# A change to a kernel

A Trainium2 kernel in raw Bass. Each change is traced through the code before it is run; then its result is given, and at the end why.

## The inputs

From the reference program:

~~~python
D_MODEL = 1024
BATCH = 1
SEQ = 512
DEPTH = 1
NORM_EPS = 1e-6
NEG_INF = -1e30
TOP_BONUS = 1e9
NUM_BUCKETS = 32
T5_MAX_DISTANCE = 128
NSA_HEADS = 8
NSA_KV_GROUPS = 2
NSA_HEAD_DIM = 64
CMP_LEN = 32
CMP_STRIDE = 16
SEL_BLOCK = 64
SEL_TOPK = 16
WINDOW = 512
NSA_Q_BLOCK = 128
NSA_WIDTH = NSA_HEADS * NSA_HEAD_DIM
NSA_KV_WIDTH = NSA_KV_GROUPS * NSA_HEAD_DIM
N_NSA_BRANCH = 3
GLA_HEADS = 4
GLA_KEY_DIM = 64
GLA_VAL_DIM = 128
GLA_GATE_RANK = 16
GLA_GATE_TAU = 16.0
GLA_CHUNK = 64
MOBA_HEADS = 8
MOBA_HEAD_DIM = 64
MOBA_BLOCK = 256
MOBA_TOPK = 3
MOBA_Q_BLOCK = 32
MOBA_WIDTH = MOBA_HEADS * MOBA_HEAD_DIM
N_BRANCHES = 3
FFN_HIDDEN = ((8 * D_MODEL + 3 * 256 - 1) // (3 * 256)) * 256
D_IN = sum(SPLIT_SIZES)
kernel_name = 'hybrid_nsa_gla_moba_block'
_drawn_inputs = setup_inputs
def setup_inputs(seed: int = 0) -> dict:
    key = jax.random.key(seed)
    ks = jax.random.split(key, 22)
    L, dk = DEPTH, NSA_HEAD_DIM
    def nrm(k, shape, scale):
        return jax.random.normal(k, shape, jnp.float32) * scale
    return {
        'x': nrm(ks[0], (BATCH, SEQ, D_MODEL), 1.0),
        'rel_bias': nrm(ks[1], (NUM_BUCKETS, NSA_HEADS + MOBA_HEADS), 0.2),
        'norm_mix_pre': 1.0 + nrm(ks[2], (L, D_MODEL), 0.02),
        'norm_mix_post': 1.0 + nrm(ks[3], (L, D_MODEL), 0.02),
        'norm_ffn_pre': 1.0 + nrm(ks[4], (L, D_MODEL), 0.02),
        'norm_ffn_post': 1.0 + nrm(ks[5], (L, D_MODEL), 0.02),
        'w_in': nrm(ks[6], (L, D_MODEL, D_IN), D_MODEL ** -0.5),
        'nsa_pe_k': nrm(ks[7], (L, CMP_LEN, dk), 0.1),
        'nsa_pe_v': nrm(ks[8], (L, CMP_LEN, dk), 0.1),
        'nsa_cmp_k_w1': nrm(ks[9], (L, CMP_LEN * dk, dk), (CMP_LEN * dk) ** -0.5),
        'nsa_cmp_k_w2': nrm(ks[10], (L, dk, dk), dk ** -0.5),
        'nsa_cmp_v_w1': nrm(ks[11], (L, CMP_LEN * dk, dk), (CMP_LEN * dk) ** -0.5),
        'nsa_cmp_v_w2': nrm(ks[12], (L, dk, dk), dk ** -0.5),
        'gla_gate_w2': nrm(ks[13], (L, GLA_GATE_RANK, GLA_HEADS * GLA_KEY_DIM), GLA_GATE_RANK ** -0.5),
        'gla_gate_b': nrm(ks[14], (L, GLA_HEADS * GLA_KEY_DIM), 0.1),
        'gla_norm': 1.0 + nrm(ks[15], (L, GLA_VAL_DIM), 0.02),
        'w_branch_a': nrm(ks[16], (L, NSA_WIDTH, D_MODEL), NSA_WIDTH ** -0.5),
        'w_branch_b': nrm(ks[17], (L, GLA_HEADS * GLA_VAL_DIM, D_MODEL), (GLA_HEADS * GLA_VAL_DIM) ** -0.5),
        'w_branch_c': nrm(ks[18], (L, MOBA_WIDTH, D_MODEL), MOBA_WIDTH ** -0.5),
        'w_out': nrm(ks[19], (L, D_MODEL, D_MODEL), D_MODEL ** -0.5),
        'w_ffn_in': nrm(ks[20], (L, D_MODEL, 2 * FFN_HIDDEN), D_MODEL ** -0.5),
        'w_ffn_out': nrm(ks[21], (L, FFN_HIDDEN, D_MODEL), FFN_HIDDEN ** -0.5),
    }
def setup_inputs(seed=0):
    import zlib
    import numpy as np
    out = dict(_drawn_inputs(seed))
    spreads = {}
    factors = {'norm_mix_post': 3.635,
     'norm_ffn_pre': 3.462,
     'norm_ffn_post': 16.234,
     'nsa_pe_k': 34.768,
     'gla_norm': 3.809,
     'rel_bias': 2.716,
     'nsa_pe_v': 4.48}
    for name, (base, spread) in spreads.items():
        noise = np.random.default_rng([zlib.crc32(name.encode()), seed]).standard_normal(out[name].shape)
        drawn = base * np.exp(spread * noise) if base else spread * noise
        out[name] = jnp.asarray(drawn.astype(out[name].dtype))
    for name, factor in factors.items():
        out[name] = (out[name] * factor).astype(out[name].dtype)
    return out
~~~

## The kernel

This version passes the check below. Parts that the changes do not touch are left out, as marked.

~~~python
from contextlib import ExitStack
import numpy as np
import concourse.bass as bass
from concourse import mybir
F32 = mybir.dt.float32
F32R = mybir.dt.float32r
BF16 = mybir.dt.bfloat16
U16 = mybir.dt.uint16
U8 = mybir.dt.uint8
ALU = mybir.AluOpType
ACT = mybir.ActivationFunctionType
AX = mybir.AxisListType
P = 128
SEQ, D = 512, 1024
NT = SEQ // P
KD = D // P
# ... lines 17 to 22 left out
A_Q, A_KC, A_VC, A_KS, A_VS, A_KW, A_VW, A_G = 0, 512, 640, 768, 896, 1024, 1152, 1280
B_Q, B_K, B_V, B_R, B_LR = 1304, 1560, 1816, 2328, 2840
C_Q, C_K, C_V, M_G = 2856, 3368, 3880, 4392
STRAIGHT = ([("ag", 0), ("blr", 0), ("bq", 0), ("bq", 1), ("bk", 0), ("bk", 1)]
# ... lines 27 to 29 left out
            + [("cq", j) for j in range(4)] + [("ck", j) for j in range(4)] + [("cv", j) for j in range(4)])
C_MERGE = len(STRAIGHT)
C_OUT = C_MERGE + 8 * 6
C_FIN = C_OUT + 8
C_FOUT = C_FIN + 2 * NF
# ... lines 35 to 46 stand in the diff
    for c, (kind, j) in enumerate(STRAIGHT):
        if kind in ("bv", "br", "nv", "cv"):
            continue
        if kind in ("w1k", "w1v") and j == 1:
            index[c] = n - 1
            continue
        index[c] = n
        n += 1
    return index
SINGLE = single_bank_chunks()
TM_USE = {"bv": 0, "br": 1, "ot": 2, "nv": 3, "cv": 4}
AUX = (["lrT", "z0", "z1", "bT0", "bT1"] + [f"lv{l}_{t}" for l in range(8) for t in range(NT)]
       + ["kd0", "kd1", "o0", "s0", "o1", "s1", "o2", "s2", "o3", "cmp"])
AUX_AT = {name: i for i, name in enumerate(AUX)}
NSA_UNITS = [(br, 4 * g + p, i) for p in range(4) for g in range(2) for i in range(NT) for br in ("s", "w")]
# ... lines 62 to 67 stand in the diff
        def sem(name):
            return ctx.enter_context(nc.semaphore(name))
        bank = [ctx.enter_context(nc.psum_tensor(f"bank{i}", [P, 512], F32)) for i in range(8)]
        def at(kib, name, shape, dt=F32):
            return nc.alloc_sbuf_tensor_at(name, shape, dt, offset=int(SBUF_BASE + kib * 1024))
# ... lines 73 to 78 left out
        ident = at(67, "ident", [P, P])
        tri = at(67.5, "tri", [P, P])
        lmask = at(106, "lmask", [P, 8, P], U16)
        gate = at(69, "gate", [P, NT, 24])
# ... lines 83 to 90 left out
        cmpb = at(108, "cmpb", [P, NT, 8, 32])
# ... lines 92 to 97 left out
        aqh = at(112, "aq_hi", [P, 4, SEQ], F32R)
        aql = at(120, "aq_lo", [P, 4, SEQ], F32R)
# ... lines 100 to 110 left out
        bT = at(192, "bT", [P, 1024])
        attnT = at(196, "attnT", [P, NT, 4, P])
# ... lines 113 to 148 stand in the diff
        silu = at(124, "silu", [P, 2, SEQ])
        small_in, onehot_in, mask_in, wpre_in = sem("small_in"), sem("onehot_in"), sem("mask_in"), sem("wpre_in")
        x_in = [sem(f"x_in{t}") for t in range(NT)]
        xr_in, posts_in, wfpost_in, stored = sem("xr_in"), sem("posts_in"), sem("wfpost_in"), sem("stored")
        w_in = [sem(f"w_in{s}") for s in range(RAW_SLOTS)]
        w_hi = sem("w_hi")
        w_lo_pool, w_lo_dve = sem("w_lo_pool"), sem("w_lo_dve")
        w_used = sem("w_used")
        const_ready, zeros_ready = sem("const_ready"), sem("zeros_ready")
        dchain = sem("dchain")
# ... lines 159 to 164 left out
        tm_free = [sem(f"tm_free{t}") for t in range(NT)]
        aux_done = sem("aux_done")
        aux_free = [sem("aux_free6"), sem("aux_free7")]
        gate_ready, pe_col = sem("gate_ready"), sem("pe_col")
        lr_ready, softplus, ls_ready = sem("lr_ready"), sem("softplus"), sem("ls_ready")
        e_ready, ex_ready, z_ready = sem("e_ready"), sem("ex_ready"), sem("z_ready")
        kd_ready, o_sq, o_ms, o_rstd = sem("kd_ready"), sem("o_sq"), sem("o_ms"), sem("o_rstd")
        state_ready, o_ready, ot_hi = sem("state_ready"), sem("o_ready"), sem("ot_hi")
        ot_full = sem("ot_full")
        hid_u, hid_e, hid_ready, cmp_ready = sem("hid_u"), sem("hid_e"), sem("hid_ready"), sem("cmp_ready")
# ... lines 175 to 183 stand in the diff
        n_hi, n_lo = sem("n_hi"), sem("n_lo")
        f_sig, f_free, a_hi, a_lo = sem("f_sig"), sem("f_free"), sem("a_hi"), sem("a_lo")
        z_full, z_sq, z_ms, z_rstd, out_ready = (sem("z_full"), sem("z_sq"), sem("z_ms"), sem("z_rstd"),
                                                 sem("out_ready"))
        pe_rows = sem("pe_rows")
# ... lines 189 to 196 left out
        def single_out(eng, c):
            eng.wait_ge(s_free[SINGLE[c] % 2], SINGLE[c] // 2 + 1)
# ... lines 199 to 216 left out
        def slot_of(kind, j=0):
            return STRAIGHT.index((kind, j))
        def qkv(u):
            br, h, i = UNITS[u]
            if br == "m":
                b, p = 64 * (h % 2), h // 2
                return (cqh[b:b + 64, p], cql[b:b + 64, p], kmh[b:b + 64, p], kml[b:b + 64, p],
                        cv[:, :, 64 * h:64 * h + 64])
            g, p, s = h // 4, h % 4, 0 if br == "s" else 1
            b = 64 * g
# ... lines 227 to 241 stand in the diff
            for half in range(2):
                sa.wait_ge(n_T, 2 * t + half + 1)
# ... lines 244 to 278 stand in the diff
                ve.tensor_tensor(hl[:, 4 * half:4 * half + 4, P * t:P * t + P],
                                 bank[4 * half + t][:, :].rearrange("p (k c) -> p k c", k=4),
                                 hh[:, 4 * half:4 * half + 4, P * t:P * t + P].bitcast(F32),
# ... lines 282 to 290 stand in the diff
            ve.tensor_tensor(pcs[:, :, :], pcs[:, :, :], cst[:, 0, :].unsqueeze(2).broadcast_to([P, 32, 32]),
                             ALU.subtract).then_inc(cs_sub, 1)
            ve.wait_ge(cs_exp, 1)
            link(ve.tensor_reduce(cst[:, 1, :], pcs[:, :, :], AX.X, ALU.add))
            link(ve.tensor_scalar(cst[:, 1, :], cst[:, 1, :], 1e-20, None, ALU.max))
            link(ve.reciprocal(cst[:, 2, :], cst[:, 1, :]))
            ve.wait_ge(gate_ready, 1)
            link(ve.tensor_tensor(cst[:, 3, :].rearrange("p (t h) -> p t h", t=NT),
                                  cst[:, 2, :].rearrange("p (t h) -> p t h", t=NT),
# ... lines 300 to 370 stand in the diff
                    for g in range(2):
                        last = te.transpose(bank[6 + k][:, (2 * (t % 2) + g) * P:(2 * (t % 2) + g) * P + P],
# ... lines 373 to 434 stand in the diff
            for t in range(NT):
                sp.dma_start(xs[:, t, :], x_d[t * P:(t + 1) * P, :]).then_inc(x_in[t], 16)
            sp.dma_start(wpre[:, :], rows_d[0, :, :]).then_inc(wpre_in, 16)
            def fetch(c):
                if c >= RAW_SLOTS:
                    sp.wait_ge(w_hi, c - RAW_SLOTS + 1)
                    lo_split(sp, c - RAW_SLOTS)
                sp.dma_start(raw[:, c % RAW_SLOTS, :], wpack[c, :, :]).then_inc(w_in[c % RAW_SLOTS], 16)
# ... lines 443 to 449 stand in the diff
            with sp.Fori(0, (N_CHUNKS - first) // RAW_SLOTS) as i:
                for j in range(RAW_SLOTS):
                    c = first + j
                    sp.wait_ge(w_lo_dve, i * RAW_SLOTS + (c - RAW_SLOTS + 1 - C_MERGE))
# ... lines 454 to 458 left out
            sp.dma_start(wfpost[:, :], rows_d[3, :, :]).then_inc(wfpost_in, 16)
# ... lines 460 to 464 left out
        def _(pool):
# ... lines 466 to 476 left out
            def lo(c):
                s, b = c % RAW_SLOTS, c % SPLIT_SLOTS
                n = WIDTH.get(STRAIGHT[c][0], CHUNK)
                landed(pool, s, c // RAW_SLOTS)
# ... lines 481 to 492 stand in the diff
                if c + 2 < C_MERGE:
                    lo(c + 2)
                k = c - slot_of("w1k")
                if 0 <= k < NT:
# ... lines 497 to 507 stand in the diff
                                   ALU.pow).then_inc(y_rstd, 1)
# ... lines 509 to 516 left out
        def _(sa):
# ... lines 518 to 527 left out
            for i in range(10):
                sa.wait_ge(table_full, i + 1)
                ps = bank[i % 8]
                if i < 2:
                    for k in range(2):
                        ins = sa.activation(cmpb[:, 2 * i + k].rearrange("p h n -> p n h"),
                                            ps[:, 256 * k:256 * k + 256].rearrange("p (n h) -> p n h", h=8),
                                            ACT.Copy)
                else:
                    ins = sa.activation(band[:, :, 32 * (i - 2):32 * (i - 1)].rearrange("p h c -> p c h"),
                                        ps[:, :].rearrange("p (c h) -> p c h", h=16), ACT.Copy)
                ins.then_inc(table_out, 1)
                if i in (4, 6):
                    t = i // 2
                    sa.wait_ge(x_in[t], 16)
                    sa.activation(gr[:, 0:2, :].rearrange("p a b -> p (a b)"), xs[:, t, :], ACT.Square,
                                  accum_out=stat[:, 12 + t:13 + t]).then_inc(sq_act, 1)
# ... lines 545 to 553 left out
            for c in range(C_MERGE):
                kind, j = STRAIGHT[c]
                hi(c + 2)
                ps = single_bank(c) if c in SINGLE else None
# ... lines 558 to 560 left out
                if kind == "ag":
                    sa.activation(gate[:, :, :].rearrange("p t g -> p (t g)"), ps[:, 0:96], ACT.Exp,
                                  scale=-1.0).then_inc(done, 1)
# ... lines 564 to 631 left out
                if c == 20:
                    for t in range(NT):
                        sa.wait_ge(ot_full, t + 1)
                        sa.activation(obh[:, :, P * t:P * t + P], bank[t][:, :].rearrange("p (h c) -> p h c", h=4),
                                      ACT.Copy, scale=small[:, S_GNORM:S_GNORM + 1]).then_inc(ot_hi, 1)
                    sa.wait_ge(hid_u, 1)
                    sa.activation(ghid[:, 3, :], ghid[:, 2, :], ACT.Exp, scale=-1.0).then_inc(hid_e, 1)
# ... lines 639 to 650 stand in the diff
                        c = C_MERGE + 2 * s + 2 + part
                        n = CHUNK if part == 0 or s == 5 else CHUNK // 2
                        if part == 1:
                            sa.wait_ge(w_used, i * 12 + C_MERGE + 2 * s + 1)
                            sa.wait_ge(d_free, i * 6 + s + 1)
                            sa.activation(sig[:, s % 2, :], bank[s % 2][:, :], ACT.Sigmoid).then_inc(d_sig, 1)
                        sa.wait_ge(w_in[c % RAW_SLOTS], i * 48 + 16 * (c // RAW_SLOTS + 1))
                        sa.wait_ge(w_used, i * 12 + c - SPLIT_SLOTS + 1)
                        sa.activation(wh[:, c % 2, 0:n], raw[:, c % RAW_SLOTS, 0:n], ACT.Copy).then_inc(w_hi, 1)
# ... lines 660 to 665 left out
            for t in range(NT):
                y_tile_done(sa, t)
                for half in range(2):
                    if 2 * t + half + t > 0:
                        sa.wait_ge(y_sq, 2 * t + half)
                    sa.activation(junk[:, :], bank[4 * (1 - half) + t][:, :], ACT.Square,
                                  accum_out=stat[:, 48 + 2 * t + half:49 + 2 * t + half]).then_inc(y_sq, 1)
                sa.wait_ge(x1_ready, t + 1)
                sa.activation(xn[:, t % 2, :], x1[:, t, :], ACT.Square,
                              accum_out=stat[:, 28 + t:29 + t]).then_inc(x_sq, 1)
# ... lines 676 to 719 left out
        def _(ve):
            chain = [0]
            def link(ins):
                chain[0] += 1
                ins.then_inc(dchain, 1)
                ve.wait_ge(dchain, chain[0])
# ... lines 726 to 796 left out
            for c in range(C_MERGE):
# ... lines 798 to 870 left out
                if 16 <= c < 20:
# ... lines 872 to 894 left out
                    for h in range(4):
                        ins = ve.scalar_tensor_tensor(out=gr[:, t, P * h:P * h + P], in0=ps_o[:, P * h:P * h + P],
# ... lines 897 to 899 left out
                if c == 20:
# ... lines 901 to 916 left out
                    ve.tensor_tensor(ghid[:, 5, :], ghid[:, 3, :], ghid[:, 0, :], ALU.mult).then_inc(hid_ready, 1)
                if c == 21:
                    aux_full(ve, "cmp")
                    ps_c = aux_bank("cmp")
                    for g in range(2):
                        link(ve.tensor_copy(ckh[64 * g:64 * g + 64, :], ps_c[0:64, 32 * g:32 * g + 32]))
                        link(ve.tensor_tensor(ckl[64 * g:64 * g + 64, :], ps_c[0:64, 32 * g:32 * g + 32],
                                              ckh[64 * g:64 * g + 64, :].bitcast(F32), ALU.subtract))
                        for r in range(4):
                            ins = ve.tensor_copy(cvv[32 * r:32 * r + 32, g, :], ps_c[32 * g:32 * g + 32, 64:128])
# ... lines 927 to 938 stand in the diff
                        c = C_MERGE + 2 * s + 2 + part
                        n = CHUNK if part == 0 or s == 5 else CHUNK // 2
                        ve.wait_ge(w_hi, i * 12 + c + 1)
                        ve.tensor_tensor(wl[:, c % 2, 0:n], raw[:, c % RAW_SLOTS, 0:n],
                                         wh[:, c % 2, 0:n].bitcast(F32), ALU.subtract).then_inc(w_lo_dve, 1)
# ... lines 944 to 1045 left out
        def _(te):
# ... lines 1047 to 1052 left out
            def three(out, lh, ll, rh, rl, start, stop):
                mm(out, ll, rh, start=start, stop=False, skip_group_check=True)
                mm(out, lh, rl, start=False, stop=False, skip_group_check=True)
                return mm(out, lh, rh, start=False, stop=stop, skip_group_check=True)
# ... lines 1057 to 1091 left out
            def level(l):
                for t in range(NT):
# ... lines 1094 to 1097 left out
                    for h in (0, 2, 1, 3):
# ... lines 1099 to 1101 left out
                        cols = slice(512 * p + P * t, 512 * p + P * t + P)
# ... lines 1103 to 1106 left out
            def token_major(c):
                kind, j = STRAIGHT[c]
                b = c % 2
# ... lines 1110 to 1121 stand in the diff
                                     hl[:, nk * j + k, t * P:t * P + P], wh[:, b, cols], wl[:, b, cols],
                                     j == 0 and k == 0, j == n_j - 1 and k == nk - 1)
# ... lines 1124 to 1126 left out
            def chunk(c):
# ... lines 1128 to 1131 left out
                if c == 0:
                    te.wait_ge(h_lo, KD)
                if c in SINGLE and not (kind in ("w1k", "w1v") and j == 1):
# ... lines 1135 to 1142 stand in the diff
                        for k in range(KD):
                            last = three(ps[:, w * t:w * t + w], hh[:, k, t * P:t * P + P], hl[:, k, t * P:t * P + P],
                                         wh[:, b, w * k:w * k + w], wl[:, b, w * k:w * k + w], k == 0, k == KD - 1)
                elif kind in ("bv", "br", "nv", "cv"):
                    last = token_major(c)
                elif kind in ("w1k", "w1v"):
                    kv = 0 if kind == "w1k" else 1
                    ps = single_bank(c)
                    if j == 0:
                        single_out(te, slot_of("kc" if kv == 0 else "vc"))
                    for g in (j, 1 - j):
# ... lines 1154 to 1156 left out
                        for k in range(16):
                            l = 16 * j + k
                            first = j == 0 and k == 0 and g == 0
# ... lines 1160 to 1165 left out
            for c in range(C_MERGE):
# ... lines 1167 to 1203 left out
                if 16 <= c < 20:
# ... lines 1205 to 1217 left out
                    for h in (0, 2, 1, 3) if t > 0 else ():
# ... lines 1219 to 1221 left out
                        last = mm(aux_bank(f"o{t}")[:, P * h:P * h + P],
                                  zz[b:b + 64, 1, 512 * p + P * t:512 * p + P * t + P],
                                  state[b:b + 64, p, P * (h % 2):P * (h % 2) + P], start=False, stop=True,
                                  skip_group_check=True)
# ... lines 1226 to 1233 left out
                if c == 20:
                    for t in range(NT):
                        te.wait_ge(tm_free[t], TM_USE["ot"])
# ... lines 1237 to 1240 left out
                if c == 21:
                    te.wait_ge(hid_ready, 1)
                    aux_free_for("cmp")
                    ps = aux_bank("cmp")
                    mm(ps[0:64, 0:64], small[0:64, S_CK2:S_CK2 + 64], ghid[:, 5, 0:64], start=True, stop=True)
# ... lines 1246 to 1259 stand in the diff
                    te.wait_ge(d_free, i * 6 + s + 1)
                    te.wait_ge(w_hi, i * 12 + c + 1)
                    te.wait_ge(w_lo_dve, i * 12 + c + 1 - C_MERGE)
                    feature_major(bank[s % 2][:, :], 0).then_inc(w_used, 1)
# ... lines 1264 to 1269 stand in the diff
                c = C_OUT + m
                half, q = m // 4, m % 4
                te.wait_ge(w_hi, c + 1)
                lo_split(te, c)
                if m == 4:
                    te.wait_ge(d_free, 26)
                for t in range(NT):
                    for k in range(2):
                        kk = 2 * q + k
                        cols = slice(512 * k, 512 * k + 512)
# ... lines 1280 to 1301 left out
            def down(k, t, start, stop):
                b = k % 2
                for half in range(2):
                    cols = slice(512 * half, 512 * half + 512)
# ... lines 1306 to 1350 left out
        cols = np.nonzero(d >= 0)[0]
# ... lines 1352 to 1364 left out
    cols = {"bq": (B_Q, P), "bk": (B_K, P), "kc": (A_KC, P), "vc": (A_VC, P), "ks": (A_KS, P), "kw": (A_KW, P),
            "cq": (C_Q, P), "ck": (C_K, P), "ag": (A_G, 24), "blr": (B_LR, 16)}
    for kind, j in STRAIGHT:
        if kind in cols:
# ... lines 1369 to 1372 left out
        elif kind in ("bv", "br", "cv"):
# ... lines 1374 to 1425 left out
~~~

## The check

Each version is built for the chip and then run in the instruction-level simulator with its race detector on. The run must end, and the outputs must be finite and agree with the reference within bounds. A version can fail by a data race, a semaphore race, a deadlock, NaN or inf, wrong values, a read of memory that it has not written, or a refusal by the build. The simulator fills memory that was never written with NaN and refuses most reads of bytes that still belong to an earlier tile. The race detector takes semaphore waits and drains, with what follows from them, as order. Queue order serves between TensorE's matmuls and transposes, except in the row-tile case below; on another engine it does not order a compute instruction's write after an earlier compute instruction's read, whatever the distance. It also counts as data races, when nothing orders them, two engines on one PSUM bank and 32-partition quadrant, reads included; two matmuls from different row tiles of one tiling mode into one bank and quadrant; and two Pool instructions in which different Q7 cores both read or both write the same 16 partitions, the cores being counted from each operand's start partition. A wait on an engine's compute instruction covers its earlier compute instructions. Most reads of SBUF or PSUM bytes last written under another tensor's name are refused, padding included.

## Change 1, to the kernel above

~~~diff
--- before.py
+++ after.py
@@ -35,12 +35,12 @@
 N_CHUNKS = C_FOUT + NF
 WIDTH = {"ag": KD * 24, "blr": KD * 16}
 FIRST_MOBA = STRAIGHT.index(("cq", 0))
+CMP_BACK = FIRST_MOBA + 3
 S_GNORM, S_GB, S_W2, S_REL, S_PEK, S_PEV, S_CK2, S_CV2, S_END = 0, 1, 257, 513, 529, 561, 593, 657, 721
 D0, D_TABLE = 544, 1056
 GELU_1 = 2 * (2 / np.pi) ** 0.5
 GELU_3 = GELU_1 * 0.044715
 SBUF_BASE = 16512
-CMP_BANK = [6, 7, 2, 3]
 LEVELS = [64, 32, 16, 8, 4, 2, 1]
 def single_bank_chunks():
     index, n = {}, 0
@@ -62,6 +62,9 @@
 MOBA_UNITS = [("m", h, i) for h in range(8) for i in range(NT)]
 UNITS = NSA_UNITS + MOBA_UNITS
 N_NSA = len(NSA_UNITS)
+T_LAG, PV_LAG = 3, 5
+STEPS = len(UNITS) + PV_LAG + 1
+NSA_OUT = [N_NSA + PV_LAG + 2 + 2 * t for t in range(NT)]
 def program(nc, wpack, small_d, rows_d, onehot_d, mask_d, x_d, out_d):
     ctx = ExitStack()
     with ctx:
@@ -113,36 +116,38 @@
         state = at(204, "state", [P, 2, 256])
         lr = at(206, "lr", [P, NT, 16])
         ebl = at(206.5, "ebl", [P, 8])
-        sc = at(160, "sc", [P, 4, 512])
-        pT = at(168, "pT", [P, 2, 512])
-        oah = at(172, "oa_hi", [P, 4, SEQ], F32R)
-        oal = at(180, "oa_lo", [P, 4, SEQ], F32R)
         pcs = at(188, "pcs", [P, NT * 8, 32])
         pcT = at(192, "pcT", [P, NT, 256])
-        och = at(188, "oc_hi", [P, 4, SEQ], F32R)
-        ocl = at(196, "oc_lo", [P, 4, SEQ], F32R)
+        sc = at(164, "sc", [P, 4, 512])
+        pT = at(188, "pT", [P, 2, 512])
+        oa = at(172, "oa", [P, NT, 512])
+        oah = at(112, "oa_hi", [P, 4, SEQ], F32R)
+        oal = at(120, "oa_lo", [P, 4, SEQ], F32R)
         ckh = at(204, "ck_hi", [P, 32], F32R)
         ckl = at(204.125, "ck_lo", [P, 32], F32R)
         cvv = at(204.25, "cvv", [P, 2, 64])
-        ast = at(204.75, "ast", [P, 4, 8])
+        ast = at(204.75, "ast", [P, 8, 4])
         cst = at(205, "cst", [P, 4, 32])
-        cqh = at(112, "cq_hi", [P, 4, SEQ], F32R)
-        cql = at(120, "cq_lo", [P, 4, SEQ], F32R)
-        kmh = at(128, "ckey_hi", [P, 4, SEQ], F32R)
-        kml = at(136, "ckey_lo", [P, 4, SEQ], F32R)
-        cv = at(144, "cv", [P, NT, 512])
-        meh = at(112, "me_hi", [P, KD, SEQ], F32R)
-        mel = at(128, "me_lo", [P, KD, SEQ], F32R)
-        sig = at(144, "sig", [P, 2, SEQ])
-        mrg = at(148, "mrg", [P, 2, SEQ])
-        prod = at(152, "prod", [P, SEQ])
+        cqh = at(140, "cq_hi", [P, 4, SEQ], F32R)
+        cql = at(148, "cq_lo", [P, 4, SEQ], F32R)
+        kmh = at(180, "ckey_hi", [P, 4, SEQ], F32R)
+        kml = at(196, "ckey_lo", [P, 4, SEQ], F32R)
+        cv = at(156, "cv", [P, NT, 512])
+        oc = at(128, "oc", [P, NT, 512])
+        och = at(140, "oc_hi", [P, 4, SEQ], F32R)
+        ocl = at(148, "oc_lo", [P, 4, SEQ], F32R)
+        meh = at(156, "me_hi", [P, KD, SEQ], F32R)
+        mel = at(172, "me_lo", [P, KD, SEQ], F32R)
+        sig = at(188, "sig", [P, 2, SEQ])
+        mrg = at(192, "mrg", [P, 2, SEQ])
+        prod = at(196, "prod", [P, SEQ])
         xr = at(88, "xr", [P, NT, D])
         wpost = at(104, "wpost", [P, D])
         wfpre = at(108, "wfpre", [P, D])
-        x1 = at(144, "x1", [P, NT, D])
-        xn = at(160, "xn", [P, 2, D])
-        junk = at(168, "junk", [P, 512])
-        wfpost = at(170, "wfpost", [P, D])
+        x1 = at(128, "x1", [P, NT, D])
+        xn = at(144, "xn", [P, 2, D])
+        junk = at(152, "junk", [P, 512])
+        wfpost = at(160, "wfpost", [P, D])
         act = at(72, "act", [P, NF, SEQ])
         ash = at(116, "as_hi", [P, 2, SEQ], F32R)
         asl = at(120, "as_lo", [P, 2, SEQ], F32R)
@@ -175,9 +180,10 @@
         cs_full, cs_sub, cs_exp, cs_prob, cs_tr, cs_T = (sem("cs_full"), sem("cs_sub"), sem("cs_exp"),
                                                          sem("cs_prob"), sem("cs_tr"), sem("cs_T"))
         bias_ready, s_full, s_max, s_exp = sem("bias_ready"), sem("s_full"), sem("s_max"), sem("s_exp")
-        s_rcp, s_prob, t_full, pv_done = sem("s_rcp"), sem("s_prob"), sem("t_full"), sem("pv_done")
+        s_rcp, t_full, pv_done, o_out = sem("s_rcp"), sem("t_full"), sem("pv_done"), sem("o_out")
         t_out = [sem("t_out_act"), sem("t_out_dve")]
-        head_hi, head_lo = sem("head_hi"), sem("head_lo")
+        cmp_full, cmp_out = sem("cmp_full"), sem("cmp_out")
+        b_T, b_hi, b_lo = sem("b_T"), sem("b_hi"), sem("b_lo")
         d_sig, d_free, d_acc, d_mh, d_ml = sem("d_sig"), sem("d_free"), sem("d_acc"), sem("d_mh"), sem("d_ml")
         y_full, y_sq, y_ms, y_rstd, x1_ready = sem("y_full"), sem("y_sq"), sem("y_ms"), sem("y_rstd"), sem("x1_ready")
         x_sq, x_ms, x_rstd, n_ready, n_T = sem("x_sq"), sem("x_ms"), sem("x_rstd"), sem("n_ready"), sem("n_T")
@@ -227,15 +233,13 @@
             return (aqh[b:b + 64, p], aql[b:b + 64, p], akh[b:b + 64, s], akl[b:b + 64, s],
                     av[:, :, 128 * s + 64 * g:128 * s + 64 * g + 64])
         def head_of(u):
-            per = 8 if u < N_NSA else 4
-            n = u // 8 if u < N_NSA else 8 + (u - N_NSA) // 4
-            k = (u if u < N_NSA else u - N_NSA) % per
-            return n, k == 0, k == per - 1
-        def head_last_unit(n):
-            return 8 * n + 7 if n < 8 else N_NSA + 4 * (n - 8) + 3
+            return (u // 8, u % 8 == 0) if u < N_NSA else (8 + (u - N_NSA) // 4, (u - N_NSA) % 4 == 0)
+        def group_of(u):
+            return (u // 2, u % 2 == 0, u % 2 == 1) if u < N_NSA else (u - N_NSA // 2, True, True)
         def bias_head(n):
-            u = head_last_unit(n)
-            return UNITS[u][1] + (8 if UNITS[u][0] == "m" else 0)
+            return UNITS[8 * n][1] if n < 8 else n
+        def bank_of_output(k):
+            return bank[6 + k % 2] if k < NT else bank[k]
         def level_view(ap, s):
             return ap.rearrange("p (n u s) -> p n u s", u=2, s=s)
         def transposed_hi(sa, t):
@@ -244,35 +248,35 @@
                 sa.activation(hh[:, 4 * half:4 * half + 4, P * t:P * t + P],
                               bank[4 * half + t][:, :].rearrange("p (k c) -> p k c", k=4),
                               ACT.Copy).then_inc(n_hi, 1)
-        def head_rows(n):
-            br, h, _ = UNITS[head_last_unit(n)]
-            hi_, lo_ = (och, ocl) if br == "m" else (oah, oal)
-            b = 64 * (h % 2)
-            return hi_[b:b + 64, h // 2, :], lo_[b:b + 64, h // 2, :]
-        def attention_act(sa, u0, u1):
-            for u in range(u0, u1 + 5):
-                if u0 <= u - 1 < u1:
-                    v = u - 1
-                    n = P * (UNITS[v][2] + 1)
-                    sa.wait_ge(s_max, v + 1)
-                    sa.activation(sc[:, v % 4, 0:n], sc[:, v % 4, 0:n], ACT.Exp, bias=ast[:, v % 4, 0:1],
-                                  scale=-1.0, accum_out=ast[:, v % 4, 1:2]).then_inc(s_exp, 1)
-                v = u - 4
-                if u0 <= v < u1 and v % 2 == 0:
+        def output_hi(sa, k):
+            sa.wait_ge(b_T, k + 1)
+            t = k % NT
+            sa.activation((oah if k < NT else och)[:, :, P * t:P * t + P],
+                          bank_of_output(k)[:, :].rearrange("p (n c) -> p n c", n=4), ACT.Copy).then_inc(b_hi, 1)
+        def output_lo(ve, k):
+            ve.wait_ge(b_hi, k + 1)
+            t = k % NT
+            hi_, lo_ = (oah, oal) if k < NT else (och, ocl)
+            ve.tensor_tensor(lo_[:, :, P * t:P * t + P], bank_of_output(k)[:, :].rearrange("p (n c) -> p n c", n=4),
+                             hi_[:, :, P * t:P * t + P].bitcast(F32), ALU.subtract).then_inc(b_lo, 1)
+        def attention_act(sa):
+            for u in range(STEPS):
+                if u < len(UNITS):
+                    n = P * (UNITS[u][2] + 1)
+                    sa.wait_ge(s_max, u + 1)
+                    sa.activation(sc[:, u % 4, 0:n], sc[:, u % 4, 0:n], ACT.Exp, bias=ast[:, u % 8, 0:1],
+                                  scale=-1.0, accum_out=ast[:, u % 8, 1:2]).then_inc(s_exp, 1)
+                v = u - T_LAG
+                if 0 <= v < len(UNITS) and v % 2 == 0:
                     n = P * (UNITS[v][2] + 1)
                     sa.wait_ge(t_full, v + 1)
                     if v >= 2:
                         sa.wait_ge(pv_done, v - 1)
                     sa.activation(pT[:, 0, 0:n], bank[2][:, 0:n], ACT.Copy).then_inc(t_out[0], 1)
-                v = u - 6
-                if u0 <= v < u1 and head_of(v)[2]:
-                    k = head_of(v)[0]
-                    sa.wait_ge(pv_done, head_last_unit(k) + 1)
-                    sa.activation(head_rows(k)[0], bank[4 + k % 2][0:64, :], ACT.Copy).then_inc(head_hi, 1)
-            for v in range(max(u0, u1 - 1), u1):
-                k = head_of(v)[0]
-                sa.wait_ge(pv_done, head_last_unit(k) + 1)
-                sa.activation(head_rows(k)[0], bank[4 + k % 2][0:64, :], ACT.Copy).then_inc(head_hi, 1)
+                if u in NSA_OUT:
+                    output_hi(sa, NSA_OUT.index(u))
+            for t in range(NT):
+                output_hi(sa, NT + t)
         def transposed_lo(ve, t):
             for half in range(2):
                 ve.wait_ge(n_hi, 2 * t + half + 1)
@@ -282,9 +286,9 @@
                                  ALU.subtract).then_inc(n_lo, 1)
         def compressed_scores(ve, link):
             for t in range(NT):
-                ve.wait_ge(cs_full, t + 1)
-                ins = ve.tensor_tensor(pcs[:, 8 * t:8 * t + 8, :], bank[CMP_BANK[t]][:, 0:256].rearrange(
-                    "p (h n) -> p h n", h=8), cmpb[:, t, :, :], ALU.add)
+                ve.wait_ge(cs_full, t // 2 + 1)
+                ins = ve.tensor_tensor(pcs[:, 8 * t:8 * t + 8, :], bank[6 + t // 2][:, 256 * (t % 2):256 * (t % 2) + 256]
+                                       .rearrange("p (h n) -> p h n", h=8), cmpb[:, t, :, :], ALU.add)
                 link(ins)
             link(ve.tensor_reduce(cst[:, 0, :], pcs[:, :, :], AX.X, ALU.max))
             link(ve.tensor_scalar(cst[:, 0, :], cst[:, 0, :], -1e29, None, ALU.max))
@@ -300,71 +304,86 @@
                                   gate[:, :, :].rearrange("p t (h b) -> p t h b", b=3)[:, :, :, 0], ALU.mult))
             ve.tensor_tensor(pcs[:, :, :], pcs[:, :, :], cst[:, 3, :].unsqueeze(2).broadcast_to([P, 32, 32]),
                              ALU.mult).then_inc(cs_prob, 1)
-        def attention_dve(ve, u0, u1, link):
+        def attention_dve(ve, link):
             def full_bias(n):
                 h = bias_head(n)
                 ve.tensor_copy(fullb[:, n % 2, 0:256], band[:, h, 0:1].broadcast_to([P, 256])).then_inc(bias_ready, 1)
                 ve.tensor_copy(fullb[:, n % 2, 256:512], band[:, h, :]).then_inc(bias_ready, 1)
-            if u0 == 0:
-                full_bias(0)
-            for u in range(u0, u1 + 5):
-                if u < u1:
+            full_bias(0)
+            for u in range(STEPS):
+                if u < len(UNITS):
                     n = P * (UNITS[u][2] + 1)
-                    k, first, _ = head_of(u)
+                    k, first = head_of(u)
                     ve.wait_ge(s_full, u + 1)
                     if u >= 4:
                         ve.wait_ge(t_full, u - 3)
                     if first:
                         ve.wait_ge(bias_ready, 2 * k + 2)
                     ve.tensor_tensor_reduce(sc[:, u % 4, 0:n], bank[u % 2][:, 0:n], fullb[:, k % 2, 512 - n:512],
-                                            -1.0, 3e38, ALU.add, ALU.min, ast[:, u % 4, 0:1]).then_inc(s_max, 1)
+                                            -1.0, 3e38, ALU.add, ALU.min, ast[:, u % 8, 0:1]).then_inc(s_max, 1)
                     if first and k + 1 < 16:
+                        if k > 0:
+                            ve.wait_ge(s_max, u)
                         full_bias(k + 1)
-                v = u - 2
-                if u0 <= v < u1:
+                v = u - 1
+                if 0 <= v < len(UNITS):
+                    br, h, i = UNITS[v]
                     ve.wait_ge(s_exp, v + 1)
-                    link(ve.tensor_scalar(ast[:, v % 4, 2:3], ast[:, v % 4, 1:2], 1e-20, None, ALU.max))
-                    br, h, i = UNITS[v]
                     if br == "m":
-                        ve.reciprocal(ast[:, v % 4, 4:5], ast[:, v % 4, 2:3]).then_inc(s_rcp, 1)
+                        ve.reciprocal(ast[:, v % 8, 2:3], ast[:, v % 8, 1:2]).then_inc(s_rcp, 1)
                     else:
-                        link(ve.reciprocal(ast[:, v % 4, 3:4], ast[:, v % 4, 2:3]))
                         g = 3 * h + (1 if br == "s" else 2)
-                        ve.tensor_tensor(ast[:, v % 4, 4:5], ast[:, v % 4, 3:4], gate[:, i, g:g + 1],
+                        link(ve.reciprocal(ast[:, v % 8, 3:4], ast[:, v % 8, 1:2]))
+                        ve.tensor_tensor(ast[:, v % 8, 2:3], ast[:, v % 8, 3:4], gate[:, i, g:g + 1],
                                          ALU.mult).then_inc(s_rcp, 1)
-                v = u - 4
-                if u0 <= v < u1 and v % 2 == 1:
+                v = u - T_LAG
+                if 0 <= v < len(UNITS) and v % 2 == 1:
                     n = P * (UNITS[v][2] + 1)
                     ve.wait_ge(t_full, v + 1)
                     if v >= 2:
                         ve.wait_ge(pv_done, v - 1)
                     ve.tensor_copy(pT[:, 1, 0:n], bank[3][:, 0:n]).then_inc(t_out[1], 1)
-                v = u - 6
-                if u0 <= v < u1 and head_of(v)[2]:
-                    head_low(ve, head_of(v)[0])
-            for v in range(max(u0, u1 - 1), u1):
-                head_low(ve, head_of(v)[0])
-        def head_low(ve, k):
-            hi_, lo_ = head_rows(k)
-            ve.wait_ge(head_hi, k + 1)
-            ve.tensor_tensor(lo_, bank[4 + k % 2][0:64, :], hi_.bitcast(F32), ALU.subtract).then_inc(head_lo, 1)
-        def compressed(te, mm, three, other_rows):
+                    if v == len(UNITS) - 1:
+                        ve.wait_ge(t_out[0], len(UNITS) // 2)
+                        ve.engine_nop().then_inc(d_free, 2)
+                v = u - PV_LAG - 1
+                if 0 <= v < len(UNITS) and group_of(v)[2]:
+                    n = group_of(v)[0]
+                    br, h, i = UNITS[v]
+                    ps = bank[4 + n % 2]
+                    ve.wait_ge(pv_done, v + 1)
+                    ve.wait_ge(s_rcp, v + 1)
+                    if br == "m":
+                        ve.tensor_scalar(oc[:, i, 64 * h:64 * h + 64], ps[:, 0:64], ast[:, v % 8, 2:3], None,
+                                         ALU.mult).then_inc(o_out, 1)
+                    else:
+                        head = oa[:, i, 64 * h:64 * h + 64]
+                        if n == 0:
+                            ve.wait_ge(cmp_out, 4)
+                        link(ve.scalar_tensor_tensor(out=head, in0=ps[:, 0:64], scalar=ast[:, (v - 1) % 8, 2:3],
+                                                     in1=head, op0=ALU.mult, op1=ALU.add))
+                        ve.scalar_tensor_tensor(out=head, in0=ps[:, 64:128], scalar=ast[:, v % 8, 2:3], in1=head,
+                                                op0=ALU.mult, op1=ALU.add).then_inc(o_out, 1)
+                if u in NSA_OUT:
+                    output_lo(ve, NSA_OUT.index(u))
+            for t in range(NT):
+                output_lo(ve, NT + t)
+        def compressed_scores_pe(te, three, other_rows):
             te.wait_ge(cmp_ready, 8)
             single_out(te, slot_of("aq", 3))
             single_out(te, slot_of("aq", 2))
-            for t in range(NT):
-                if CMP_BANK[t] >= 6:
-                    te.wait_ge(cmp_ready, 8)
-                else:
-                    te.wait_ge(tm_free[CMP_BANK[t]], 4)
+            for k in range(2):
                 for h in range(8):
-                    r = slice(64 * (h // 4), 64 * (h // 4) + 64)
                     if h == 4:
                         other_rows(last)
-                    cols = slice(t * P, t * P + P)
-                    last = three(bank[CMP_BANK[t]][:, 32 * h:32 * h + 32], aqh[r, h % 4, cols], aql[r, h % 4, cols],
-                                 ckh[r, :], ckl[r, :], True, True)
+                    for t in (2 * k, 2 * k + 1):
+                        r = slice(64 * (h // 4), 64 * (h // 4) + 64)
+                        cols = slice(t * P, t * P + P)
+                        at_ = 256 * (t % 2) + 32 * h
+                        last = three(bank[6 + k][:, at_:at_ + 32], aqh[r, h % 4, cols], aql[r, h % 4, cols],
+                                     ckh[r, :], ckl[r, :], True, True)
                 last.then_inc(cs_full, 1)
+        def compressed_transposes(te):
             te.wait_ge(cs_prob, 1)
             for k in range(2):
                 for t in range(2 * k, 2 * k + 2):
@@ -373,62 +392,72 @@
                                             pcs[:, 8 * t + 4 * g:8 * t + 4 * g + 4, :].rearrange("p h n -> p (h n)"),
                                             ident[:, :])
                 last.then_inc(cs_tr, 1)
-        def attention_pe(te, mm, three, u0, u1):
-            for u in range(u0, u1 + 4):
-                if u < u1:
+        def compressed_values(te, mm, j):
+            te.wait_ge(cs_T, 2)
+            if j >= 2:
+                te.wait_ge(cmp_out, j - 1)
+            r = 32 * j
+            for t in range(NT):
+                for g in range(2):
+                    at_ = 64 * (2 * t + g)
+                    last = mm(bank[6 + j % 2][:, at_:at_ + 64], pcT[r:r + 32, t, g * P:g * P + P],
+                              cvv[r:r + 32, g, :], start=True, stop=True, skip_group_check=True)
+            last.then_inc(cmp_full, 1)
+        def output_transposes(te, k):
+            t = k % NT
+            if k < NT:
+                te.wait_ge(o_out, 32)
+                if k < 2:
+                    te.wait_ge(cmp_out, 4)
+                else:
+                    te.wait_ge(b_lo, k - 1)
+            else:
+                te.wait_ge(o_out, 64)
+                te.wait_ge(b_lo, NT)
+            for p in range(4):
+                last = te.transpose(bank_of_output(k)[:, P * p:P * p + P], (oa if k < NT else oc)[:, t, P * p:P * p + P],
+                                    ident[:, :])
+            last.then_inc(b_T, 1)
+        def attention_pe(te, mm, three):
+            for t in range(NT):
+                te.wait_ge(tm_free[t], 5)
+            single_out(te, slot_of("ck", 3))
+            single_out(te, slot_of("ck", 2))
+            for u in range(STEPS):
+                if u < len(UNITS):
                     br, h, i = UNITS[u]
                     qh, ql, kh, kl, _ = qkv(u)
                     n, cols = P * (i + 1), slice(P * i, P * i + P)
-                    if u >= 2 and u >= u0 + 2:
+                    if u >= 2:
                         te.wait_ge(s_max, u - 1)
-                    if u in (0, 1):
-                        te.wait_ge(cs_prob, 1)
-                        te.wait_ge(tm_free[u], 4)
-                    if u0 == N_NSA and u in (u0, u0 + 1):
-                        te.wait_ge(tm_free[u - u0], 5)
-                        single_out(te, slot_of("ck", 3))
-                        single_out(te, slot_of("ck", 2))
                     three(bank[u % 2][:, 0:n], qh[:, cols], ql[:, cols], kh[:, 0:n], kl[:, 0:n], True,
                           True).then_inc(s_full, 1)
-                v = u - 3
-                if u0 <= v < u1:
-                    i = UNITS[v][2]
-                    te.wait_ge(s_prob, v + 1)
+                v = u - T_LAG
+                if 0 <= v < len(UNITS):
+                    te.wait_ge(s_exp, v + 1)
                     if v >= 2:
                         te.wait_ge(t_out[v % 2], v // 2)
-                    if v < 2:
-                        te.wait_ge(tm_free[2 + v], 4)
-                    if u0 == N_NSA and v in (u0, u0 + 1):
-                        te.wait_ge(tm_free[2 + v - u0], 5)
-                    for j in range(i + 1):
+                    for j in range(UNITS[v][2] + 1):
                         last = te.transpose(bank[2 + v % 2][:, P * j:P * j + P], sc[:, v % 4, P * j:P * j + P],
                                             ident[:, :])
                     last.then_inc(t_full, 1)
-                v = u - 4
-                if u0 <= v < u1:
+                v = u - PV_LAG
+                if 0 <= v < len(UNITS):
                     br, h, i = UNITS[v]
                     values = qkv(v)[4]
-                    k, first, final = head_of(v)
-                    if first:
-                        if k >= 2 and k not in (8, 9):
-                            te.wait_ge(head_lo, k - 1)
-                        elif k < 2:
-                            single_out(te, slot_of("aq", 2 + k))
-                            single_out(te, slot_of("aq", 3 - k))
-                            te.wait_ge(cs_T, 2)
-                        else:
-                            single_out(te, slot_of("ck", 2))
-                            single_out(te, slot_of("ck", 3))
+                    n, first, _ = group_of(v)
+                    if first and n >= 2:
+                        te.wait_ge(o_out, n - 1)
                     te.wait_ge(t_out[v % 2], v // 2 + 1)
-                    out = bank[4 + k % 2][0:64, P * i:P * i + P]
+                    at_ = 64 if br == "w" else 0
                     for j in range(i + 1):
-                        last = mm(out, values[:, j, :], pT[:, v % 2, P * j:P * j + P], start=j == 0 and br != "w",
-                                  stop=j == i and br == "m", skip_group_check=True)
-                    if br == "w":
-                        g, r = h // 4, 32 * (h % 4)
-                        last = mm(out, cvv[r:r + 32, g, :], pcT[r:r + 32, i, g * P:g * P + P], start=False, stop=True,
-                                  skip_group_check=True)
+                        last = mm(bank[4 + n % 2][:, at_:at_ + 64], pT[:, v % 2, P * j:P * j + P], values[:, j, :],
+                                  start=j == 0, stop=j == i, skip_group_check=True)
                     last.then_inc(pv_done, 1)
+                if u in NSA_OUT:
+                    output_transposes(te, NSA_OUT.index(u))
+            for t in range(NT):
+                output_transposes(te, NT + t)
         @block.sync
         def _(sp):
             sp.dma_start(small[:, :], small_d[:, :]).then_inc(small_in, 16)
@@ -443,7 +472,7 @@
             first = C_MERGE + 2 * RAW_SLOTS
             for c in range(first):
                 fetch(c)
-            sp.wait_ge(head_lo, 16)
+            sp.wait_ge(s_max, len(UNITS))
             sp.dma_start(xr[:, :, :], x_d.rearrange("(t p) d -> p t d", p=P)).then_inc(xr_in, 16)
             sp.dma_start(wpost[:, :], rows_d[1, :, :]).then_inc(posts_in, 16)
             sp.dma_start(wfpre[:, :], rows_d[2, :, :]).then_inc(posts_in, 16)
@@ -481,12 +510,6 @@
                 pool.wait_ge(w_hi, c + 1)
                 pool.tensor_tensor(wl[:, b, 0:n], raw[:, s, 0:n], wh[:, b, 0:n].bitcast(F32),
                                    ALU.subtract).then_inc(w_lo_pool, 1)
-            def scale(u):
-                n = P * (UNITS[u][2] + 1)
-                pool.wait_ge(s_rcp, u + 1)
-                pool.wait_ge(s_exp, u + 1)
-                pool.tensor_tensor(sc[:, u % 4, 0:n], sc[:, u % 4, 0:n],
-                                   ast[:, u % 4, 4:5].broadcast_to([P, n]), ALU.mult).then_inc(s_prob, 1)
             lo(0)
             lo(1)
             for c in range(C_MERGE):
@@ -497,11 +520,6 @@
                     pool.wait_ge(o_ms, k + 1)
                     pool.tensor_tensor(stat[:, 32 + 4 * k:36 + 4 * k], stat[:, 16 + 4 * k:20 + 4 * k],
                                        minus_half[:, 0:4], ALU.pow).then_inc(o_rstd, 1)
-                if c == FIRST_MOBA - 1:
-                    for u in range(N_NSA):
-                        scale(u)
-            for u in range(N_NSA, len(UNITS)):
-                scale(u)
             for t in range(NT):
                 pool.wait_ge(y_ms, t + 1)
                 pool.tensor_tensor(stat[:, 8 + t:9 + t], stat[:, 4 + t:5 + t], minus_half[:, 0:1],
@@ -639,12 +657,18 @@
                 if c == FIRST_MOBA - 1:
                     sa.wait_ge(cs_sub, 1)
                     sa.activation(pcs[:, :, :], pcs[:, :, :], ACT.Exp).then_inc(cs_exp, 1)
+                if c == CMP_BACK:
                     for k in range(2):
                         sa.wait_ge(cs_tr, k + 1)
                         sa.activation(pcT[:, 2 * k:2 * k + 2, :].rearrange("p a b -> p (a b)"), bank[6 + k][:, :],
                                       ACT.Copy).then_inc(cs_T, 1)
-                    attention_act(sa, 0, N_NSA)
-            attention_act(sa, N_NSA, len(UNITS))
+                if c > CMP_BACK and c <= CMP_BACK + 4:
+                    j = c - CMP_BACK - 1
+                    sa.wait_ge(cmp_full, j + 1)
+                    sa.activation(oa[:, :, :].rearrange("p t (g h c) -> p t g h c", g=2, h=4)[:, :, :, j, :],
+                                  bank[6 + j % 2][:, :].rearrange("p (t g c) -> p t g c", t=NT, g=2),
+                                  ACT.Copy).then_inc(cmp_out, 1)
+            attention_act(sa)
             with sa.Fori(0, 4) as i:
                 for s in range(6):
                     for part in range(2):
@@ -927,12 +951,9 @@
                             ins.then_inc(cmp_ready, 1)
                 if c == FIRST_MOBA - 1:
                     compressed_scores(ve, link)
-                    attention_dve(ve, 0, N_NSA, link)
                 if c + 2 >= C_MERGE:
                     lo(c + 2)
-            attention_dve(ve, N_NSA, len(UNITS), link)
-            ve.wait_ge(t_out[0], len(UNITS) // 2)
-            ve.engine_nop().then_inc(d_free, 2)
+            attention_dve(ve, link)
             with ve.Fori(0, 4) as i:
                 for s in range(6):
                     for part in range(2):
@@ -1110,12 +1131,8 @@
                 nk, width, n_j = (4, 256, 2) if kind == "nv" else (2, 512, 4)
                 for t in range(NT):
                     if j == 0:
-                        if TM_USE[kind] and kind != "cv":
+                        if TM_USE[kind]:
                             te.wait_ge(tm_free[t], TM_USE[kind])
-                        if kind == "cv":
-                            te.wait_ge(s_max, N_NSA)
-                            te.wait_ge(t_out[0], N_NSA // 2)
-                            te.wait_ge(t_out[1], N_NSA // 2)
                     for k in range(nk):
                         cols = slice(k * width, k * width + width)
                         last = three(bank[t][:, 0:width], hh[:, nk * j + k, t * P:t * P + P],
@@ -1135,8 +1152,6 @@
                     n = SINGLE[c]
                     if n >= 2:
                         te.wait_ge(s_free[n % 2], n // 2)
-                    if c >= FIRST_MOBA:
-                        te.wait_ge(head_lo, 8)
                 if kind in ("ag", "blr"):
                     ps, w = single_bank(c), 24 if kind == "ag" else 16
                     for t in range(NT):
@@ -1246,14 +1261,13 @@
                     mm(ps[0:64, 64:128], ghid[:, 5, 64:128], small[0:64, S_CV2:S_CV2 + 64], start=True,
                        stop=True).then_inc(aux_done, 1)
                 if c == FIRST_MOBA - 1:
-                    compressed(te, mm, three, other_rows)
-                    attention_pe(te, mm, three, 0, N_NSA)
-            attention_pe(te, mm, three, N_NSA, len(UNITS))
+                    compressed_scores_pe(te, three, other_rows)
+                if c == CMP_BACK:
+                    compressed_transposes(te)
+                if c > CMP_BACK and c <= CMP_BACK + 4:
+                    compressed_values(te, mm, c - CMP_BACK - 1)
+            attention_pe(te, mm, three)
             branch = [(oah, oal), (obh, obl), (och, ocl)]
-            te.wait_ge(head_lo, 16)
-            te.wait_ge(s_max, len(UNITS))
-            te.wait_ge(t_out[0], len(UNITS) // 2)
-            te.wait_ge(t_out[1], len(UNITS) // 2)
             with te.Fori(0, 4) as i:
                 for s in range(6):
                     c = C_MERGE + 2 * s
@@ -1264,6 +1278,10 @@
                     te.wait_ge(w_hi, i * 12 + c + 2)
                     te.wait_ge(w_lo_dve, i * 12 + c + 2 - C_MERGE)
                     xh, xl = branch[s % 3]
+                    if s % 3 == 0:
+                        te.wait_ge(b_lo, NT)
+                    if s % 3 == 2:
+                        te.wait_ge(b_lo, 2 * NT)
                     feature_major(bank[2 + s % 2][:, :], 1, nk=4, xh=xh, xl=xl).then_inc(w_used, 1)
             te.wait_ge(d_ml, 8)
             for m in range(8):
~~~

### Trace

1. Hunks in order.
- Constants: adds `CMP_BACK`, removes `CMP_BANK`.
- Constants: adds `T_LAG`, `PV_LAG`, `STEPS`, `NSA_OUT`.
- Layout: moves sc, pT, cq, ckey, cv, oa_hi/lo, oc_hi/lo, me, sig, mrg, prod, x1, xn, junk, wfpost; adds oa and oc; `ast` becomes [P,8,4].
- Semaphores: drops s_prob, head_hi, head_lo; adds o_out, cmp_full, cmp_out, b_T, b_hi, b_lo.
- Helpers: group_of, bank_of_output, output_hi, output_lo.
- Attention on ACT, DVE and PE becomes one pipeline over all units. PV now uses pT as the stationary operand and scales afterwards.
- Compressed scores use banks 6 and 7, and compressed values are added during the MoBA chunks.
- SP waits `s_max`; Pool loses `scale`.
- Chunk loops and the merge loop get matching calls and waits.

2. Counts. NSA_UNITS holds 4·2·4·2 = 64 units and MOBA_UNITS 32, so there are 96 units and STEPS = 102. NSA groups are 0..31. Unit 64 gives group 64-32 = 32, unit 95 gives 63, so `o_out` ends at 64. The last group runs at u = 95+6 = 101, the final trip. NSA_OUT = [71,73,75,77]. `bias_head`: n=0..7 takes UNITS[8n][1] and n=8..15 is n itself, which equals h+8. All agree.

3. SBUF, during the MoBA chunks: aqh 112-120, aql 120-128, cq 140-156, cv 156-164, sc 164-172, oa 172-180, kmh 180-188, pcs 188-192, pcT 192-196, kml 196-204, ckh from 204. These are disjoint. The placements of akh, akl and av are left out; the first MoBA query buffer starts at 140. What the GLA phase kept at 140-160 is also left out. Its writers come after PE's `te.wait_ge(cmp_ready, 8)`, a DVE increment at c == 21, and after PE's own earlier reads. The printed lines show no conflict.

4. Does pT at 188 destroy pcs? Its first write waits `t_full` ≥ 1, which PE issues after the pcs transposes. No. oc at 128 is first written for unit 64 after `pv_done` ≥ 65, later than QK of unit 63, so old key bytes are dead. oah over aqh is written after `b_T` ≥ 1 at PE step 71. och over cqh is written after `b_T` ≥ 5, past QK of unit 95.

5. Compressed part. Bank 6 takes t=0,1 and bank 7 t=2,3, 256 columns each; DVE waits `t // 2 + 1`, that is 1,1,2,2. Row tiles 0-63 and 64-127 share each bank. `if h == 4: other_rows(last)` stands before the first upper-row product in each k, and the k switch changes bank. Its body is left out. Transposes wait `cs_prob`, values wait `cs_T` ≥ 2. j=0 uses rows 0-31 in bank 6, j=1 bank 7, j=2 bank 6 after `cmp_out` ≥ 1, j=3 bank 7 after 2. So different row tiles never meet unordered in one bank. ACT stores (t,g,c) into head 4g+j; four j fill all eight heads of oa under its own name.

6. Can the chunk loops lock? At CMP_BACK, PE finishes its chunk, then waits for DVE's `cs_prob`, which needs ACT's `cs_exp` from FIRST_MOBA-1. ACT's `cs_tr` wait follows `hi(c + 2)`. At c = CMP_BACK+1..+4 (at most ck3), ACT waits for PE's same-c product. No later step is needed by an earlier one.

7. Pipeline, step u. QK waits `s_max` ≥ u-1 (DVE step u-2). Transposes of u-3 wait `s_exp` from ACT step u-3. PV of u-5 waits `t_out` from step u-2. For group n, `o_out` ≥ n-1 comes from DVE step 2n+3 against PE step 2n+5; in MoBA, unit v-2 at DVE step v+4 against PE step v+5. DVE's copy of u-3 needs `pv_done` u-4, reached in PE step u. First trip: QK(0) needs only `tm_free` 5 and the ck evacuations. Middle, u=71: PE issues QK 71, transposes 68, PV 66 (`o_out` ≥ 33, DVE step 70), then waits `o_out` ≥ 32, already met. ACT reaches output_hi after exp 71; DVE's output_lo follows `s_max` 72. Last, u=101: only the DVE group remains. No cycle.

8. Slot reuse. sc slot u%4: `t_full` ≥ u-3 covers unit u-4's transposes. ast column 1: ACT's write waits `s_max` u+1, which follows DVE's reciprocal of u-8. ast column 2 is the delicate one: the second scalar_tensor_tensor for odd v is not linked, and unit v+8 overwrites that column at DVE step v+9. Is that write ordered after the read? PE waits `o_out` for that group at the PV of v+3, PE step v+8, then issues QK v+9; DVE waits `s_full` v+10 at the start of step v+9. Ordered. At u=96, overwriting unit 87's value: `o_out` ≥ 56 is waited at PE step 94, and `s_full` 96 follows it. Column 3 is covered by the `s_rcp` waits in the group blocks. fullb at u=8: `s_max` ≥ 8 covers units 0..7.

9. PV numerics. `start=j == 0` for w at columns 64-127 clears only bits in the bank; PSUM's page in the Trainium skill says data stay, and the s sum is already complete. So columns 0-63 survive. pT.T @ values gives [query, 64]; multiplying afterwards by gate/sum per partition equals the removed pre-scaling. The dropped 1e-20 floor is harmless, since the extreme element contributes exp(0)=1. scalar_tensor_tensor has one PSUM tensor input and one SBUF input, which is legal, and link orders the two accumulations.

10. Output. k=0,1 on banks 6,7 wait `cmp_out` 4; k=2,3 wait `b_lo` 1,2; k=4..7 on banks 4..7 wait `o_out` 64 and `b_lo` 4. Transposing column block p gives heads 2p, 2p+1 on partitions 0-63, 64-127, matching the old head_rows. The merge waits `b_lo` 4 or 8 before branches A and C.

11. Merge banks. `d_free` gets 2 after DVE's last bank-3 copy and `t_out[0]` 48; bank 0 and 1 reads precede it. The final value 26 is unchanged. Could sig, mrg, prod or me overwrite live data? Each follows a merge product, and PE reached that after all attention reads. x1 128-144, xn 144-152 and junk 152-154 cover och/ocl only after the merge. wfpost 160-164 lies in meh, but its DMA follows `w_lo_dve` waits for late down-projection chunks, past the last read of meh. SP's `s_max` ≥ 96 covers every band, fullb and cmpb read before xr.

12. `cv` now waits `tm_free` ≥ 4, the nv evacuation. The removed attention waits guarded banks 0-3 against an NSA attention that now runs later, and attention itself waits 5.

13. Nothing found fails. The riskiest new access is the ast column 2 rewrite, closed by `ve.wait_ge(s_full, u + 1)` through PE's `te.wait_ge(o_out, n - 1)`. Remaining doubt sits in unprinted GLA placements at 140-160. The forecast is that the version passes.

Verdict before the run: it passes the check (chance of passing: 82 in 100).

### Result

The version passed the check.

## Why change 1 passed

A near version failed with a data race:

~~~text
RaceCondition: Single-core race (core 0)
WRITE(fullb_65) without proper synchronization with prior op READ(fullb_65) which is DVE instruction #640, but this WRITE is only synchronized with DVE instructions through #639.
[cut]
~~~

From that version to this one:

~~~diff
--- before.py
+++ after.py
@@ -323,4 +323,6 @@
                                             -1.0, 3e38, ALU.add, ALU.min, ast[:, u % 8, 0:1]).then_inc(s_max, 1)
                     if first and k + 1 < 16:
+                        if k > 0:
+                            ve.wait_ge(s_max, u)
                         full_bias(k + 1)
                 v = u - 1
~~~

The easiest place to break is the reuse of `fullb`. At the first unit u of head k, `full_bias(k + 1)` rewrites the slot that head k-1 used, last read by the reduce of unit u-1 on the same DVE queue. The check's rule is that queue order off TensorE does not order a compute instruction's write after an earlier compute instruction's read. The line `ve.wait_ge(s_max, u)` covers units 0 to u-1. For k = 0 nothing was read before.

The old kernel had `link(ve.tensor_scalar(...))` after every reduce, which gave that order. The change drops it, and MoBA's `ve.reciprocal(...).then_inc(s_rcp, 1)` is unlinked. NSA links still cover the boundaries up to u = 68. At 72 and 76, `output_lo` in steps 71 and 75 waits `b_hi`, which ACT raises after its `s_max` wait. The first bare boundary is therefore u = 80, with unit 79 as reader. There `s_full` ≥ 81 reaches back, through PE's `o_out` ≥ 41, only to unit 72's scaling in DVE step 78, the instruction just before the reduce of unit 79. That fits the message's read #640 and order through #639. The pair is likely, since no unit is printed. The shown wait is the only difference.

On a chip. No chip run of this version is shown, and a pass in the simulator leaves that open.

The trace in hindsight. The forecast was right. Step 8 decided it: "fullb at u=8: s_max ≥ 8 covers units 0..7" names the line that holds. It tested only u = 8, where the NSA links order the write anyway, and did not reach the MoBA boundaries such as u = 80, where the wait is needed. Step 13 gave first place to `ast` column 2; that recount holds (group read at DVE step v+6, `o_out` wait at PE step v+8, rewrite at DVE step v+9). Steps 3 and 5 rested on left-out lines, the GLA placements at 140-160 and the body of `other_rows`; the pass settles both for the simulator.

To carry over. When a change removes linked or waited instructions from a DVE loop, recheck each double-buffered slot whose reader and next writer are both on DVE, in every kind of unit, and find the wait that now covers the last read.
